# A change to a kernel

A Trainium2 kernel in raw Bass. Each change is traced through the code before it is run; then its result is given, and at the end why.

## The inputs

From the reference program:

~~~python
D_MODEL = 1024
BATCH = 1
SEQ = 256
DEPTH = 2
HEAD_DIM = 64
N_HEADS_GDN = 6
N_HEADS_DSW = 6
N_HEADS_SB = 4
D_GDN = N_HEADS_GDN * HEAD_DIM
D_DSW = N_HEADS_DSW * HEAD_DIM
D_SB = N_HEADS_SB * HEAD_DIM
D_MIX = D_GDN + D_DSW + D_SB
CONV_WIDTH = 4
GDN_CHUNK = 64
DSW_CONFIGS = ((128, 1), (512, 4), (2048, 16))
SB_BLOCK = 128
D_FF = 2816
N_EXPERTS = 8
TOP_K = 2
MOE_D_FF = 3584
PLE_DIM = 256
N_DENSE = (DEPTH + 1) // 2
N_MOE = DEPTH // 2
RMS_EPS = 1e-6
IN_SPLITS = (D_GDN,) * 4 + (N_HEADS_GDN,) * 2 + (D_DSW,) * 3 + (D_SB,) * 3
D_IN = 4 * D_GDN + 2 * N_HEADS_GDN + 3 * D_DSW + 3 * D_SB
kernel_name = 'hybrid_gdn_dilated_stickbreaking_moe'
F32 = jnp.float32
_drawn_inputs = setup_inputs
def setup_inputs(seed: int = 0) -> dict:
    key = jax.random.key(seed)
    ks = jax.random.split(key, 24)
    def nrm(k, shape, scale):
        return scale * jax.random.normal(k, shape, F32)
    dt = jnp.exp(jax.random.uniform(ks[6], (DEPTH, N_HEADS_GDN), F32, math.log(1e-3), math.log(1e-1)))
    return {
        'x': nrm(ks[0], (BATCH, SEQ, D_MODEL), 1.0),
        'p': nrm(ks[1], (DEPTH, BATCH, SEQ, PLE_DIM), 1.0),
        'attn_norm_w': 1.0 + nrm(ks[2], (DEPTH, D_MODEL), 0.02),
        'w_in': nrm(ks[3], (DEPTH, D_MODEL, D_IN), D_MODEL ** -0.5),
        'conv_w': nrm(ks[4], (DEPTH, CONV_WIDTH, 3 * D_GDN), CONV_WIDTH ** -0.5),
        'a_log': jnp.log(jax.random.uniform(ks[5], (DEPTH, N_HEADS_GDN), F32, 1.0, 16.0)),
        'dt_bias': dt + jnp.log(-jnp.expm1(-dt)),
        'gdn_norm_w': 1.0 + nrm(ks[7], (DEPTH, HEAD_DIM), 0.02),
        'dsw_norm_w': 1.0 + nrm(ks[8], (DEPTH, HEAD_DIM), 0.02),
        'sb_norm_w': 1.0 + nrm(ks[9], (DEPTH, HEAD_DIM), 0.02),
        'w_out': nrm(ks[10], (DEPTH, D_MIX, D_MODEL), D_MIX ** -0.5),
        'ffn_norm_w': 1.0 + nrm(ks[11], (DEPTH, D_MODEL), 0.02),
        'ffn_w1': nrm(ks[12], (N_DENSE, D_MODEL, D_FF), D_MODEL ** -0.5),
        'ffn_w3': nrm(ks[13], (N_DENSE, D_MODEL, D_FF), D_MODEL ** -0.5),
        'ffn_w2': nrm(ks[14], (N_DENSE, D_FF, D_MODEL), D_FF ** -0.5),
        'router_w': nrm(ks[15], (N_MOE, D_MODEL, N_EXPERTS), D_MODEL ** -0.5),
        'moe_w1': nrm(ks[16], (N_MOE, N_EXPERTS, D_MODEL, MOE_D_FF), D_MODEL ** -0.5),
        'moe_w3': nrm(ks[17], (N_MOE, N_EXPERTS, D_MODEL, MOE_D_FF), D_MODEL ** -0.5),
        'moe_w2': nrm(ks[18], (N_MOE, N_EXPERTS, MOE_D_FF, D_MODEL), MOE_D_FF ** -0.5),
        'ple_proj': nrm(ks[19], (DEPTH, PLE_DIM, D_MODEL), PLE_DIM ** -0.5),
        'ple_norm_w': 1.0 + nrm(ks[20], (DEPTH, D_MODEL), 0.02),
        'ple_gate': nrm(ks[21], (DEPTH, D_MODEL, D_MODEL), D_MODEL ** -0.5),
        'final_norm_w': 1.0 + nrm(ks[22], (D_MODEL,), 0.02),
    }
def setup_inputs(seed=0):
    import zlib
    import numpy as np
    out = dict(_drawn_inputs(seed))
    spreads = {}
    factors = {'gdn_norm_w': 18.714,
     'dsw_norm_w': 8.245,
     'sb_norm_w': 9.881,
     'ple_norm_w': 200.0,
     'final_norm_w': 22.621,
     'ffn_norm_w': 4.719}
    for name, (base, spread) in spreads.items():
        noise = np.random.default_rng([zlib.crc32(name.encode()), seed]).standard_normal(out[name].shape)
        drawn = base * np.exp(spread * noise) if base else spread * noise
        out[name] = jnp.asarray(drawn.astype(out[name].dtype))
    for name, factor in factors.items():
        out[name] = (out[name] * factor).astype(out[name].dtype)
    return out
~~~

## The kernel

This version passes the check below. Parts that the changes do not touch are left out, as marked.

~~~python
from contextlib import ExitStack
import numpy as np
import concourse.bass as bass
from concourse import mybir
ALU = mybir.AluOpType
ACT = mybir.ActivationFunctionType
F32 = mybir.dt.float32
F32R = mybir.dt.float32r
I32 = mybir.dt.int32
AX_X = mybir.AxisListType.X
P = 128
T, D = 256, 1024
NB = T // P
# ... lines 14 to 21 left out
NE, TOPK, MFF = 8, 2, 3584
NJ = MFF // 512
# ... lines 24 to 29 left out
MORE = T * TOPK // (P + 1)
NI = NE + MORE + 1
# ... lines 32 to 36 left out
HEAD_PARTS = ((DG, HW, 0), (0, HG, NB * HW), (DG + DW, HS, NB * (HW + HG)))
OUT_CHUNKS = (3, 4, 5, 0, 1, 2, 6, 7)
NLEV = 7
# ... lines 40 to 43 left out
        self.sem, self.k = sem, 0
    def up(self):
        self.k += 1
        return 1
# ... lines 48 to 50 left out
class Tiles:
    def __init__(self):
        self.at, self.filled, self.drained, self.last, self.phase = {}, 0, {"v": 0, "a": 0}, {}, "before"
    def add(self, key, bank, who):
        self.filled += 1
        for w in who:
            self.drained[w] += 1
        before = self.last.get(bank)
        self.at[key] = dict(bank=bank, filled=self.filled, before=before, phase=self.phase,
                            back=int(self.phase == "after" and before["phase"] == "round"),
                            drained={w: self.drained[w] for w in who})
        self.last[bank] = self.at[key]
    def drain(self, key, who):
        for w in who:
            self.drained[w] += 1
        self.at[key]["drained"] = {w: self.drained[w] for w in who}
# ... lines 67 to 83 left out
    def add(key, who):
        t.add(key, n[0] % 8, who)
        n[0] += 1
# ... lines 87 to 107 left out
    for kind in ("KK", "QK"):
# ... lines 109 to 124 left out
    for key, who in (("W0", "v"), ("CS", "v"), ("S", "a"), ("CS", "v"), ("KS0", "v"), ("KS1", "v"), ("CS", "v"),
                     ("QS0", "a"), ("QS1", "a"), ("CS", "v"), ("W1", "v"), ("O0", "a"), ("O1", "v")):
# ... lines 127 to 137 left out
def ple_tiles(t, L):
# ... lines 139 to 142 left out
    for m in range(2):
        for b in range(NB):
            t.drain(("PP", L, b, m), "v")
# ... lines 146 to 148 left out
def gather_tiles(t, when):
    t.add(("GA", when, 0), 2, "av")
    t.add(("GA", when, 1), 3, "av")
def round_tiles(t, last):
    ph = "last" if last else "each"
# ... lines 154 to 161 stand in the diff
        t.add(("A", ph, 0), 0, "a")
    for m in range(2):
# ... lines 164 to 173 stand in the diff
    norm_tiles(t, 1)
    for f in range(NF):
        t.add(("H", f), f % 4, "av")
# ... lines 177 to 181 left out
    norm_tiles(t, 4)
    t.add(("LG",), 4, "a")
    t.add(("LT",), 6, "v")
# ... lines 185 to 191 stand in the diff
    round_tiles(t, False)
    per_fill = t.filled - t.base_filled
    per_drain = {w: t.drained[w] - t.base[w] for w in "va"}
    for tile in t.at.values():
        if tile["phase"] == "round" and tile["before"]["phase"] == "before":
            tile["before"], tile["back"] = t.last[tile["bank"]], 1
    t.filled, t.drained, t.phase = t.base_filled, dict(t.base), "after"
# ... lines 199 to 201 left out
def plan_loads(tiles):
    order, until, turn = [], {}, {}
    early = [0]
    def add(key, tile, signal=False, behind=None):
        order.append(key)
        if signal:
            early[0] += 1
            until[key] = ("signal", early[0])
        else:
            until[key] = ("tile", tile)
        turn[key] = tiles.at[behind or tile]["filled"]
# ... lines 213 to 230 left out
    def group(ph, j, kinds="AB"):
        for kind in kinds:
# ... lines 233 to 247 left out
    before, signals = len(order), early[0]
    rest_of_item("each")
    each = order[before:]
# ... lines 251 to 254 left out
    last = len(order) - before
    ple_loads(add, 1)
    after = order[before:]
    return dict(before=order[:before], each=each, after=after, last=last, until=until, turn=turn,
                per_signal=per_signal)
def expert_place(key):
    kind, _, j, half = key
# ... lines 262 to 267 left out
        add(("PG", L, m, 1), ("PG", L, 1, m))
CONSTS = {}
# ... lines 270 to 276 stand in the diff
def shape_constants():
    c = np.zeros((P, NCONST), np.float32)
    i = np.arange(P)
    def put(name, value):
        a, w = CONSTS[name]
        c[:, a:a + w] = np.asarray(value, np.float32).reshape(-1, w)
# ... lines 283 to 287 left out
    put("slots", np.tile(i, (P, 1)))
# ... lines 289 to 297 left out
    put("mult", m)
    b = i[:, None] < i[None, :]
    put("earlier", np.concatenate([b, np.ones((P, P)), b], 1))
    put("lower8", np.tile((np.arange(NE)[None, :] < np.arange(NE)[:, None]).reshape(1, -1), (P, 1)))
# ... lines 302 to 307 stand in the diff
COL_ROUTER = COL_CONV + DEPTH * CQ * CONV
NCOL = COL_ROUTER + KC * NE
# ... lines 310 to 312 left out
def build(nc, x, stream, experts, columns, rows, final_w, consts, out):
# ... lines 314 to 316 left out
    in_round, after = plan["before"] + plan["each"], plan["before"] + plan["after"]
# ... lines 318 to 321 left out
    with ExitStack() as ctx:
        def sb(name, shape, dt=F32):
            return ctx.enter_context(nc.sbuf_tensor(name, shape, dt))
        def sem(name):
            return ctx.enter_context(nc.semaphore(name))
# ... lines 327 to 335 left out
        hn = sb("hn", [P, NB, D])
        with nc.sbuf_tensor("attn", [P, 2 * KC * T], F32) as attn:
            pass
        xh = sb("xh", [P, KC * T], F32R)
        xl = sb("xl", [P, KC * T], F32R)
        gh = sb("gh", [P, 2, T], F32R)
# ... lines 342 to 347 stand in the diff
        off, place = 0, {}
        for k, w in sizes.items():
            place[k] = (off, w)
# ... lines 351 to 355 left out
        def cc(name, start=0, width=None):
            a, w = CONSTS[name]
            return cst[:, a + start:a + start + (w - start if width is None else width)]
        def col(n):
            return cols[:, n:n + 1]
        ident, ones = cc("ident"), cc("ones")
# ... lines 362 to 371 left out
        dec, mt, xt, xi = area("dec"), area("mt"), area("xt"), area("xi")
# ... lines 373 to 383 left out
        def part(start, width):
            return work[:, start:start + width]
# ... lines 386 to 392 left out
        pick = part(4096, 256).rearrange("p (b s) -> p b s", b=NB)
        pickg = part(4352, 256).rearrange("p (b s) -> p b s", b=NB)
        back = part(4608, 256)
        logits = part(4608, 256)[0:NE]
        ysb = part(4864, 1024)
        R0 = 5888
# ... lines 399 to 402 left out
        oidx = part(R0 + 28, 8)
        rank = part(R0 + 36, 16).rearrange("p (b e) -> p b e", b=NB)
        sel = part(R0 + 52, 16).rearrange("p (b e) -> p b e", b=NB)
        gate = part(R0 + 68, 16).rearrange("p (b e) -> p b e", b=NB)
        exl = part(R0 + 84, 16).rearrange("p (b e) -> p b e", b=NB)
        cum = part(R0 + 100, 24)
        pos1 = part(R0 + 124, 16).rearrange("p (b e) -> p b e", b=NB)
        tabf = part(R0 + 140, 8)
# ... lines 411 to 419 stand in the diff
        s_in, s_small, s_cst = sem("x_landed"), sem("small_inputs_landed"), sem("constants_landed")
        s_fw = sem("final_weight_landed")
        s_land = [sem(f"weights_landed_{i}") for i in range(RING)]
        s_fill = sem("psum_filled")
        s_used = sem("weights_used_within_a_tile")
        s_hi, s_lo = sem("weights_upper_part_ready"), sem("weights_split")
        s_free = {"v": sem("psum_drained_by_vector"), "a": sem("psum_drained_by_scalar")}
# ... lines 427 to 429 left out
        s_hn = {"v": sem("hn_block1_ready"), "a": sem("hn_block0_ready")}
# ... lines 431 to 441 left out
        s_ple = sem("ple_added")
        s_ffg = sem("dense_product_split")
# ... lines 444 to 449 stand in the diff
        def through(count, it, per):
            return count if it is None else it * per + count
        def filled(eng, key, it=None, back=0):
            eng.wait_ge(s_fill, through(tiles.at[key]["filled"] - back * per_fill, it, per_fill))
        def drained(eng, key, who, it=None, back=0):
            eng.wait_ge(s_free[who], through(tiles.at[key]["drained"][who] - back * per_drain[who], it, per_drain[who]))
# ... lines 456 to 465 left out
                now = tiles.at[key]["filled"]
# ... lines 467 to 470 left out
        def split_upper(n, it):
            nc.scalar.wait_ge(s_land[n % RING], through(16 * (n // RING + 1), it, 16 * laps))
            nc.scalar.copy(whi[:, n % RING, :], raw[:, n % RING, :]).then_inc(s_hi, 1)
        def split_lower(n, it):
            nc.vector.wait_ge(s_hi, through(n + 1, it, per_load))
            nc.vector.tensor_tensor(wlo[:, n % RING, :], raw[:, n % RING, :], whi[:, n % RING, :].bitcast(F32),
                                    ALU.subtract).then_inc(s_lo, 1)
        def ready(eng, key, it=None):
            eng.wait_ge(s_lo, through(load_at[key] + 1, it, per_load))
# ... lines 480 to 489 left out
        def _(sp):
# ... lines 491 to 494 left out
            def load(src, order, n, it=None):
                if n >= RING:
# ... lines 497 to 499 left out
                    else:
                        sp.wait_ge(s_used, through(what, it, per_signal))
# ... lines 502 to 516 left out
            sp.wait_ge(s_tab, 1)
# ... lines 518 to 535 left out
        def _(pool):
# ... lines 537 to 552 left out
            def mixers(L):
# ... lines 554 to 561 left out
                for lev in range(NLEV):
                    if lev == NLEV - 1:
                        head_rstd(L, 0)
                    for g in range(GS):
# ... lines 566 to 572 left out
                        m = cc("levels", lev * P, P).unsqueeze(1).broadcast_to([P, 3, P])
                        nc.gpsimd.tensor_tensor(cm[:, GW * g:GW * g + GW].rearrange("p (s i) -> p s i", s=3),
                                                mt[:, GW * g:GW * g + GW].rearrange("p (s i) -> p s i", s=3),
# ... lines 576 to 588 stand in the diff
            if occ in (1, 4):
                drained(eng, ("WO", occ // 3, b, 1), "v")
# ... lines 591 to 597 stand in the diff
        def _(act):
            st = Count(s_astep)
            split = Split(split_upper)
            def norm(occ, items=None):
# ... lines 602 to 612 left out
                nc.scalar.activation(hn[:, 0, :], h[:, 0, :], ACT.Copy,
                                     scale=area("rstd", 0, 1)).then_inc(s_hn["a"], 1)
# ... lines 615 to 634 left out
            def mixers(L):
# ... lines 636 to 721 left out
                nc.scalar.copy(s1, bank(("S", L), 0, 192)).then_inc(s_free["a"], 1)
# ... lines 723 to 733 left out
                nc.scalar.copy(o[:, 0, 0:DG], bank(("O0", L), 0, DG)).then_inc(s_free["a"], 1)
# ... lines 735 to 737 left out
                for c in range(4):
                    filled(act, ("OT", L, c))
                    nc.scalar.copy(xh[:, 512 * c:512 * c + 512], bank(("OT", L, c))).then_inc(s_free["a"], 1)
# ... lines 741 to 762 left out
            nc.scalar.copy(rh, cols[:, COL_ROUTER:NCOL]).then_inc(s_router, 1)
# ... lines 764 to 769 left out
            nc.scalar.copy(logits, bank(("LG",), 0, T)[0:NE]).then_inc(s_free["a"], 1)
# ... lines 771 to 773 left out
            def gathered(when, it):
                if when == "each":
                    filled(act, ("B", when, NJ - 1), it)
                for half in range(2):
                    filled(act, ("GA", when, half), it)
                    for q in range(4):
                        k = 4 * half + q
# ... lines 781 to 789 stand in the diff
                nc.scalar.activation(ms[j % 2], bank(key), ACT.Silu).then_inc(s_free["a"], 1)
            def turned(ph, j, it):
                filled(act, ("TT", ph, j), it)
                nc.scalar.copy(mTh[j % 2], bank(("TT", ph, j))).then_inc(s_free["a"], 1)
            def rest_of_item(ph, it):
                for j in range(1, NJ):
                    if j > 2:
                        drained(act, ("B", ph, j - 2), "v", it)
                    elif j == 2:
                        drained(act, ("B", "each", 0), "v", it, 1)
# ... lines 800 to 802 left out
                    if j < NJ - 1:
                        split.behind(("B", ph, j), it)
# ... lines 805 to 810 stand in the diff
                    drained(act, ("B", ph, NJ - 1), "v", it)
                    silu(ph, 0, it)
# ... lines 813 to 829 stand in the diff
            items = act.value_load(table[0:1, MORE + 3:MORE + 4], min_val=NE - 1, max_val=NE - 1 + MORE)
            split.in_round()
            with act.Fori(0, items) as i:
                rest_of_item("each", i)
# ... lines 834 to 839 left out
        def _(dve):
            st = Count(s_vstep)
            split = Split(split_lower)
            def step():
                dve.wait_ge(st.sem, st.n)
            def norm(occ, items=None):
                dve.wait_ge(s_rstd, occ + 1)
                nc.vector.tensor_scalar(hn[:, 1, :], h[:, 1, :], area("rstd", 1, 1), None, ALU.mult).then_inc(s_hn["v"], 1)
# ... lines 848 to 856 left out
            def lower_part(key, hi, lo, it=None):
                drained(dve, key, "a", it)
                nc.vector.tensor_tensor(lo, bank(key), hi.bitcast(F32), ALU.subtract).then_inc(s_free["v"], 1)
# ... lines 860 to 886 left out
            def decays(L):
# ... lines 888 to 891 left out
                nc.vector.tensor_tensor(area("gx", 6, 6), area("gc", 12, 6), area("gc", 0, 6),
                                        ALU.subtract).then_inc(st.sem, st.up())
# ... lines 894 to 930 left out
            def delta(L):
# ... lines 932 to 979 left out
                        nc.vector.tensor_tensor(prob[:, k, :], prob[:, k, :], cc("mult"), ALU.mult).then_inc(s_dpr, 1)
# ... lines 981 to 1002 left out
                for lev in range(1, NLEV):
                    for g in range(GS):
                        at = slice(GW * g, GW * g + GW)
                        last = lev == NLEV - 1
# ... lines 1007 to 1060 left out
            def head_columns(n):
                first, count, _ = HEAD_PARTS[n]
# ... lines 1063 to 1090 left out
            def add_to_residual(key, b, m, it=None):
                filled(dve, key, it)
                v = h[:, b, 512 * m:512 * m + 512]
                nc.vector.tensor_tensor(v, v, bank(key), ALU.add).then_inc(s_free["v"], 1)
# ... lines 1095 to 1111 left out
                            ins = nc.vector.tensor_copy(att[:, c - CQ, :], bank(("I", L, t), T * (c % 2), T))
# ... lines 1113 to 1149 left out
            for f in range(NF):
# ... lines 1151 to 1157 left out
                nc.vector.tensor_tensor(gl[:, f % 2, :], ffp[f % 2], gh[:, f % 2, :].bitcast(F32),
                                        ALU.subtract).then_inc(s_ffg, 1)
# ... lines 1160 to 1165 left out
            nc.vector.tensor_tensor(rl, cols[:, COL_ROUTER:NCOL], rh.bitcast(F32), ALU.subtract).then_inc(s_router, 1)
            split.behind(("Y2", 1, 1))
            ple(0)
# ... lines 1169 to 1181 stand in the diff
            nc.vector.tensor_reduce(top, lg, AX_X, ALU.max).then_inc(st.sem, st.up())
            other = [lg[:, b, :].unsqueeze(1).broadcast_to([P, NE, NE]) for b in range(NB)]
            own = [lg[:, b, :].unsqueeze(2).broadcast_to([P, NE, NE]) for b in range(NB)]
            lower8 = cc("lower8").rearrange("p (e f) -> p e f", e=NE)
            for b in range(NB):
                nc.vector.tensor_tensor(pairs[0][:, b], other[b], own[b], ALU.is_gt).then_inc(st.sem, st.up())
# ... lines 1188 to 1191 left out
            nc.vector.tensor_tensor(exl, lg, top.unsqueeze(2).broadcast_to([P, NB, NE]), ALU.subtract).then_inc(s_lsub, 1)
# ... lines 1193 to 1196 left out
            nc.vector.tensor_reduce(rank, pairs[0], AX_X, ALU.add).then_inc(st.sem, st.up())
            step()
            nc.vector.tensor_scalar(sel, rank, TOPK - 0.5, None, ALU.is_lt).then_inc(s_sel, 1)
            dve.wait_ge(s_sel, 1)
            dve.wait_ge(s_lex, 1)
            nc.vector.tensor_tensor(exl, exl, sel, ALU.mult).then_inc(st.sem, st.up())
            step()
            nc.vector.tensor_reduce(den, exl, AX_X, ALU.add).then_inc(st.sem, st.up())
# ... lines 1205 to 1212 left out
            nc.vector.tensor_tensor(pos1, cum[:, 0:16].rearrange("p (b e) -> p b e", b=NB), sel,
                                    ALU.mult).then_inc(st.sem, st.up())
            step()
# ... lines 1216 to 1222 stand in the diff
                                    ALU.mult).then_inc(st.sem, st.up())
            step()
            nc.vector.tensor_reduce(oidx, pairs[0][:, 0], AX_X, ALU.add).then_inc(st.sem, st.up())
            step()
            shape = [P, MORE + 1, NE]
            nc.vector.tensor_tensor(osel, oidx.unsqueeze(1).broadcast_to(shape), cc("item").unsqueeze(2).broadcast_to(shape),
                                    ALU.is_equal).then_inc(st.sem, st.up())
            step()
            nc.vector.tensor_tensor(osel, osel, over.unsqueeze(1).broadcast_to(shape), ALU.mult).then_inc(st.sem, st.up())
# ... lines 1232 to 1237 left out
            nc.vector.tensor_tensor(oprd[:, 4], osel, cc("expert").unsqueeze(1).broadcast_to(shape),
                                    ALU.mult).then_inc(st.sem, st.up())
            nc.vector.tensor_reduce(tabf[:, MORE + 2:MORE + 3], over, AX_X, ALU.add).then_inc(st.sem, st.up())
            step()
            nc.vector.tensor_reduce(posi[:, :, NE:NI], oprd[:, 0:2], AX_X, ALU.add).then_inc(st.sem, st.up())
            nc.vector.tensor_reduce(gati[:, :, NE:NI], oprd[:, 2:4], AX_X, ALU.add).then_inc(st.sem, st.up())
            nc.vector.tensor_reduce(tabf[:, 1:MORE + 2], oprd[:, 4], AX_X, ALU.add).then_inc(st.sem, st.up())
            nc.vector.tensor_scalar(tabf[:, 0:1], tabf[:, MORE + 2:MORE + 3], 0.0, NE - 1.0, ALU.mult,
                                    ALU.add).then_inc(st.sem, st.up())
            nc.vector.tensor_scalar(tabf[:, MORE + 3:MORE + 4], tabf[:, MORE + 2:MORE + 3], NE - 1.0, None,
                                    ALU.add).then_inc(st.sem, st.up())
            step()
            nc.vector.tensor_scalar(posi[:, :, NE:NI], posi[:, :, NE:NI], -1.0 - P, None,
# ... lines 1251 to 1256 stand in the diff
                    for q in range(4):
                        k = 4 * half + q
                        ins = nc.vector.scalar_tensor_tensor(out=xl[:, P * k:P * k + P], in0=bank(("GA", when, half), P * q, P),
# ... lines 1260 to 1269 left out
            def rest_of_item(ph, it):
                for j in range(1, NJ):
                    turned(ph, j - 1, it)
                    split.behind(("A", ph, j), it)
# ... lines 1274 to 1279 stand in the diff
                turned(ph, NJ - 1, it)
                if ph == "each":
                    split.behind(("B", ph, NJ - 1), it)
                    split.behind(("A", ph, 0), it)
                    split.behind(("YY", ph, 1), it)
# ... lines 1285 to 1295 stand in the diff
            product("first", 0, None)
            split.behind(("B", "first", 0))
            dve.wait_ge(s_tab, 1)
# ... lines 1299 to 1308 stand in the diff
            dve.wait_ge(s_rstd, 7)
            dve.wait_ge(s_fw, 16)
# ... lines 1311 to 1314 left out
        def _(pe):
            def opened(key, it=None):
                before = tiles.at[key]["before"]
                if before is None:
                    return
                back = tiles.at[key]["back"]
                for who, count in before["drained"].items():
                    pe.wait_ge(s_free[who], through(count - back * per_drain[who], it, per_drain[who]))
            def norm(occ, items=None):
                for c in range(4):
                    opened(("T", occ, c), items)
                    if c == 0:
                        pe.wait_ge(s_hn["a"], occ + 1)
                        pe.wait_ge(s_hn["v"], occ + 1)
# ... lines 1329 to 1331 left out
                    ins.then_inc(s_fill, 1)
# ... lines 1333 to 1342 left out
            def both_blocks(keys, name, width, items=None, turned=None):
                for half in range(2):
                    ready(pe, name + (half,), items)
                    for b, key in enumerate(keys):
# ... lines 1347 to 1354 left out
                        if half:
                            ins.then_inc(s_fill, 1)
# ... lines 1357 to 1559 left out
            def ple(L, items=None):
                ready(pe, ("PP", L), items)
                for m in range(2):
                    for b in range(NB):
# ... lines 1564 to 1568 left out
                        ins.then_inc(s_fill, 1)
# ... lines 1570 to 1576 left out
            def dense_down(f):
                pe.wait_ge(s_ffg, f + 1)
                ready(pe, ("w2", f // 2))
                for m in range(2):
                    for b in range(NB):
# ... lines 1582 to 1585 left out
                        if f == NF - 1:
                            ins.then_inc(s_fill, 1)
                if f % 2 and f < NF - 1:
                    ins.then_inc(s_used, 1)
            for f in range(NF):
# ... lines 1591 to 1597 left out
                ins.then_inc(s_fill, 1)
# ... lines 1599 to 1610 left out
            ins.then_inc(s_fill, 1)
# ... lines 1612 to 1615 left out
            ins.then_inc(s_fill, 1)
            opened(("POS",))
            pe.wait_ge(s_sel, 1)
            pe.matmul(bank(("POS",), 0, NE), cc("upto"), sel[:, 0, :], start=True, stop=True)
            for start in (NE, 2 * NE):
                pe.matmul(bank(("POS",), start, NE), ones, sel[:, 0, :], start=True, stop=False)
# ... lines 1622 to 1642 stand in the diff
                opened(key, it)
                for half in range(2):
                    ready(pe, key + (half,), it)
                    for q in range(4):
                        k = 4 * half + q
                        ins = product(bank(key), x_part(P * k, P), weights(key + (half,), 512 * q, 512), k == 0, k == KC - 1)
                    ins.then_inc(s_fill if half else s_used, 1)
            def turn(ph, j, it):
# ... lines 1651 to 1653 left out
                ins.then_inc(s_fill, 1)
            def down(ph, j, it):
# ... lines 1656 to 1659 left out
                for half in range(2):
                    ready(pe, ("C", ph, j, half), it)
                    for m in range(2):
# ... lines 1663 to 1667 left out
                        if j == NJ - 1 and half:
                            ins.then_inc(s_fill, 1)
                    if j < NJ - 1 or half == 0:
                        ins.then_inc(s_used, 1)
            def rest_of_item(ph, it):
                for j in range(1, NJ):
                    up("A", ph, j, it)
                    if j == 1:
                        drained(pe, ("B", "each", 0), "v", it, 1)
# ... lines 1677 to 1684 stand in the diff
                turn(ph, NJ - 1, it)
                if ph == "each":
                    drained(pe, ("GA", ph, 1), "v", it)
                    up("A", ph, 0, it)
# ... lines 1689 to 1707 stand in the diff
            pe.wait_ge(s_tab, 1)
            items = pe.value_load(table[0:1, MORE + 3:MORE + 4], min_val=NE - 1, max_val=NE - 1 + MORE)
            with pe.Fori(0, items) as i:
# ... lines 1711 to 1735 left out
        kind = key[0]
# ... lines 1737 to 1744 left out
        if kind in ("WO", "PG"):
# ... lines 1746 to 1760 left out
    for key in plan["each"]:
        n, (kind, _, j, half) = expert_place(key), key
# ... lines 1763 to 1788 left out
~~~

## The check

Each version is built for the chip and then run in the instruction-level simulator with its race detector on. The run must end, and the outputs must be finite and agree with the reference within bounds. A version can fail by a data race, a semaphore race, a deadlock, NaN or inf, wrong values, a read of memory that it has not written, or a refusal by the build. The simulator fills memory that was never written with NaN and refuses most reads of bytes that still belong to an earlier tile. The race detector takes semaphore waits and drains, with what follows from them, as order. Queue order serves between TensorE's matmuls and transposes, except in the row-tile case below; on another engine it does not order a compute instruction's write after an earlier compute instruction's read, whatever the distance. It also counts as data races, when nothing orders them, two engines on one PSUM bank and 32-partition quadrant, reads included; two matmuls from different row tiles of one tiling mode into one bank and quadrant; and two Pool instructions in which different Q7 cores both read or both write the same 16 partitions, the cores being counted from each operand's start partition. A wait on an engine's compute instruction covers its earlier compute instructions. Most reads of SBUF or PSUM bytes last written under another tensor's name are refused, padding included.

## Change 1, to the kernel above

~~~diff
--- before.py
+++ after.py
@@ -154,8 +154,11 @@
     for j in range(1, NJ):
         t.add(("A", ph, j), 2 * (j % 2), "a")
         t.add(("TT", ph, j - 1), 6 + (j - 1) % 2, "av")
-        if j == NJ - 1 and not last:
-            gather_tiles(t, ph)
+        if j == NJ - 1:
+            if last:
+                t.add(("GT",), 2, "a")
+            else:
+                gather_tiles(t, ph)
         t.add(("B", ph, j), 2 * (j % 2) + 1, "v")
     t.add(("TT", ph, NJ - 1), 6 + (NJ - 1) % 2, "av")
     if not last:
@@ -164,10 +167,9 @@
         t.add(("YY", ph, m), 4 + m, "a")
     if not last:
         t.add(("B", ph, 0), 1, "v")
-    for m, b, bank in ((0, 0, 2), (0, 1, 6), (1, 0, 7), (1, 1, 3)):
-        t.add(("SC", ph, b, m), bank, "v")
-    if not last:
-        t.add(("GT", ph), 0, "a")
+    if last:
+        for m, b, bank in ((0, 0, 2), (0, 1, 6), (1, 0, 7), (1, 1, 3)):
+            t.add(("SC", b, m), bank, "v")
 def plan_tiles():
     t = Tiles()
     mixer_tiles(t, 0)
@@ -185,7 +187,6 @@
     t.add(("POS",), 5, "v")
     gather_tiles(t, "first")
     t.add(("A", "first", 0), 0, "a")
-    t.add(("GT", "first"), 6, "a")
     t.add(("B", "first", 0), 1, "v")
     t.base_filled, t.base = t.filled, dict(t.drained)
     t.phase = "round"
@@ -270,7 +271,7 @@
 _at = 0
 for _name, _w in (("ident", P), ("ones", P), ("upto", P), ("from", P), ("headsum", P), ("slots", P),
                   ("levels", NLEV * P), ("dist", 384), ("mult", 384), ("earlier", 384), ("lower8", NE * NE),
-                  ("expert", NE), ("item", MORE + 1), ("eps", 1)):
+                  ("expert", NE), ("item", MORE + 1), ("eps", 1), ("token", NB)):
     CONSTS[_name] = (_at, _w)
     _at += _w
 NCONST = _at
@@ -302,6 +303,7 @@
     put("expert", np.tile(np.arange(NE), (P, 1)))
     put("item", np.tile(np.arange(MORE + 1), (P, 1)))
     put("eps", np.full((P, 1), EPS))
+    put("token", i[:, None] + P * np.arange(NB)[None, :])
     return c
 COL_NORM = lambda occ: occ * KC
 COL_CONV = 3 * DEPTH * KC
@@ -342,6 +344,14 @@
         gl = sb("gl", [P, 2, T], F32R)
         rh, rl = gh[:, 0, 0:KC * NE], gl[:, 0, 0:KC * NE]
         table = sb("table", [1, 8], I32)
+        token = sb("token", [P, NB], I32)
+        to_slot = sb("to_slot", [P, NB * TOPK], I32)
+        to_y = sb("to_y", [P, NB * TOPK], I32)
+        slot_token = sb("slot_token", [P, NI], I32)
+        now_token = sb("now_token", [P, 1], I32)
+        x_rows = nc.dram_tensor("x_rows", (T, D), F32, kind="Internal").ap()
+        y_rows = nc.dram_tensor("y_rows", (1 + NI * P, D), F32, kind="Internal").ap()
+        slots_dram = nc.dram_tensor("slots_dram", (P * NI, 1), I32, kind="Internal").ap()
         sizes = dict(xc=CQ * (T + 3) + 1, qkv=CQ * T, att=CA * T, z=NB * DG, dva=NB * HW * (HD + 1), sva=NB * DS,
                      dec=1536, mt=1536, xt=1536, xi=1536, ab=24, em=30, lnp=12, beta=12, g=12, gc=18, xa=12,
                      e1=24, gx=12, eg=12, ss=64, rs=68, rstd=2, nm=12, rden=12)
@@ -411,9 +421,24 @@
         posi = part(R0 + 148, NB * NI).rearrange("p (b i) -> p b i", b=NB)
         gati = part(R0 + 148 + NB * NI, NB * NI).rearrange("p (b i) -> p b i", b=NB)
         pairs = [part(R0 + 200 + 128 * i, 128).rearrange("p (b e f) -> p b e f", b=NB, e=NE) for i in range(2)]
-        osel = part(R0 + 456, (MORE + 1) * NE).rearrange("p (r e) -> p r e", e=NE)
-        oprd = part(R0 + 456 + 32, 5 * (MORE + 1) * NE).rearrange("p (a r e) -> p a r e", a=5, e=NE)
-        assert R0 + 456 + 192 <= place["z"][0]
+        osel = part(R0 + 460, (MORE + 1) * NE).rearrange("p (r e) -> p r e", e=NE)
+        oprd = part(R0 + 460 + 32, 5 * (MORE + 1) * NE).rearrange("p (a r e) -> p a r e", a=5, e=NE)
+        ranked = part(R0 + 460 + 192, TOPK * 16).rearrange("p (k b e) -> p k b e", k=TOPK, b=NB)
+        item_of = part(R0 + 460 + 224, 16).rearrange("p (b e) -> p b e", b=NB)
+        past = part(R0 + 460 + 240, 16).rearrange("p (b e) -> p b e", b=NB)
+        moved = part(R0 + 460 + 256, NE)
+        chosen = part(R0 + 460 + 264, 6 * 16).rearrange("p (a k b e) -> p a k b e", a=3, k=TOPK, b=NB)
+        of_rank = part(R0 + 460 + 360, 12).rearrange("p (a k b) -> p a k b", a=3, k=TOPK)
+        slot_row = part(R0 + 460 + 372, 4)
+        y_row = part(R0 + 460 + 376, 4)
+        y_kept = part(R0 + 460 + 380, 4)
+        y_limit = part(R0 + 460 + 384, 1)
+        assert R0 + 460 + 385 <= place["z"][0]
+        rest = part(place["xt"][0], 3 * D)
+        yg = [rest[:, D * i:D * i + D] for i in range(3)] + [part(place["z"][0], D)]
+        xg = hn[:, 0, :]
+        nil = part(place["mt"][0], D)
+        row_gate = part(R0 + 200 + 256, NB * TOPK)
         f0 = place["dec"][0]
         finw = part(f0, D)
         res = part(f0 + D, NB * D).rearrange("p (b c) -> p b c", b=NB)
@@ -444,6 +469,10 @@
         s_router = sem("router_weights_split")
         s_lsub, s_lex = sem("router_logits_shifted"), sem("router_exponentials_ready")
         s_sel, s_tab, s_pick = sem("experts_selected"), sem("item_table_ready"), sem("item_selection_ready")
+        s_nil, s_zero = sem("zeros_ready"), sem("tables_zeroed")
+        s_xrow, s_rows, s_slot = sem("normalised_rows_written"), sem("row_numbers_ready"), sem("slots_written")
+        s_stok = sem("slot_tokens_landed")
+        s_xg, s_yw, s_yg = sem("item_rows_landed"), sem("item_results_written"), sem("earlier_results_landed")
         s_res = sem("result_ready")
         def bank(key, start=0, width=512):
             return ps[:, tiles.at[key]["bank"], start:start + width]
@@ -576,13 +605,60 @@
                                                 m, ALU.mult).then_inc(s_cm, 1)
                 head_rstd(L, 1)
                 head_rstd(L, 2)
+            def zeros():
+                nc.gpsimd.memset(slot_token[:, :], 0).then_inc(s_nil, 1)
+                nc.gpsimd.memset(nil, 0.0).then_inc(s_nil, 1)
+                pool.wait_ge(s_nil, 2)
+                pool.dma_start(slots_dram.rearrange("(p i) c -> p (i c)", p=P), slot_token[:, :]).then_inc(s_zero, 16)
+                pool.dma_start(y_rows[0:1, :], nil[0:1, :]).then_inc(s_yw, 16)
+                pool.dma_start(y_rows[1 + P * (NE - 1):, :].rearrange("(i p) c -> p i c", p=P),
+                               nil.unsqueeze(1).broadcast_to([P, NI - NE + 1, D])).then_inc(s_zero, 16)
+                pool.wait_ge(s_zero, 32)
+                pool.wait_ge(s_yw, 16)
+            def slots():
+                pool.wait_ge(s_rows, 2)
+                for b in range(NB):
+                    for k in range(TOPK):
+                        n = NB * k + b
+                        pool.indirect_dma_start(slots_dram, bass.IndirectOffsetOnAxis(ap=to_slot[:, n:n + 1], axis=0),
+                                                token[:, b:b + 1], None).then_inc(s_slot, 16)
+                pool.wait_ge(s_slot, 16 * NB * TOPK)
+                pool.dma_start(slot_token[:, :], slots_dram.rearrange("(p i) c -> p (i c)", p=P)).then_inc(s_stok, 16)
+                pool.wait_ge(s_stok, 16)
+            def item_rows(it):
+                filled(pool, ("GA", "each", 1), it, 1)
+                nc.gpsimd.tensor_copy(now_token[:, :], slot_token[:, bass.ds(it + 1, 1)])
+                pool.drain()
+                pool.indirect_dma_start(xg, None, x_rows, bass.IndirectOffsetOnAxis(ap=now_token[:, 0:1], axis=0)).then_inc(
+                    s_xg, 16)
+            def item_results(it):
+                drained(pool, ("YY", "each", 1), "a", it)
+                pool.dma_start(y_rows[bass.ds(it * P + 1, P), :], ysb).then_inc(s_yw, 16)
+                pool.wait_ge(s_yw, it * 16 + 32)
+            def earlier_results():
+                for n in range(NB * TOPK):
+                    pool.indirect_dma_start(yg[n], None, y_rows,
+                                            bass.IndirectOffsetOnAxis(ap=to_y[:, n:n + 1], axis=0)).then_inc(s_yg, 16)
             nc.gpsimd.memset(area("rs", 32, 32), -0.5).then_inc(st.sem, st.up())
             pool.wait_ge(st.sem, st.n)
             mixers(0)
             rstd(1)
+            zeros()
             rstd(2)
             mixers(1)
             rstd(4)
+            for who in "av":
+                pool.wait_ge(s_hn[who], 5)
+            pool.dma_start(x_rows.rearrange("(b p) c -> p b c", p=P), hn[:, :, :]).then_inc(s_xrow, 16)
+            slots()
+            pool.wait_ge(s_xrow, 16)
+            filled(pool, ("GA", "first", 1))
+            pool.wait_ge(s_tab, 1)
+            items = pool.value_load(table[0:1, MORE + 3:MORE + 4], min_val=NE - 1, max_val=NE - 1 + MORE)
+            with pool.Fori(0, items) as i:
+                item_rows(i)
+                item_results(i)
+            earlier_results()
             rstd(5)
             rstd(6)
         def residual_ready(eng, occ, b, items):
@@ -591,7 +667,7 @@
             elif occ == 2:
                 drained(eng, ("Y2", b, 1), "v")
             elif occ == 5:
-                drained(eng, ("SC", "last", b, 1), "v", items)
+                drained(eng, ("SC", b, 1), "v", items)
             elif occ in (3, 6):
                 eng.wait_ge(s_ple, 4 * (occ // 3) - 1 + b)
         @block.scalar
@@ -781,9 +857,9 @@
                         ins = nc.scalar.activation(xh[:, P * k:P * k + P], bank(("GA", when, half), P * q, P), ACT.Copy,
                                                    scale=col(COL_NORM(4) + k))
                     ins.then_inc(s_free["a"], 1)
-            def scatter_matrix(when, it):
-                filled(act, ("GT", when), it)
-                nc.scalar.copy(back, bank(("GT", when), 0, T)).then_inc(s_free["a"], 1)
+            def scatter_matrix(it):
+                filled(act, ("GT",), it)
+                nc.scalar.copy(back, bank(("GT",), 0, T)).then_inc(s_free["a"], 1)
             def silu(ph, j, it):
                 key = ("A", ph, j)
                 filled(act, key, it)
@@ -805,6 +881,8 @@
                 if ph == "each":
                     gathered(ph, it)
                     split.behind(("B", ph, NJ - 1), it, most=2)
+                else:
+                    scatter_matrix(it)
                 turned(ph, NJ - 1, it)
                 if ph == "each":
                     split.behind(("B", ph, NJ - 1), it)
@@ -813,17 +891,16 @@
                     split.behind(("A", ph, 0), it)
                 else:
                     split.behind(("B", ph, NJ - 1), it)
+                act.wait_ge(s_yw, through(16, it, 16))
                 for m in range(2):
                     filled(act, ("YY", ph, m), it)
                     nc.scalar.copy(ysb[:, 512 * m:512 * m + 512], bank(("YY", ph, m))).then_inc(s_free["a"], 1)
                 if ph == "each":
                     split.behind(("YY", ph, 1), it)
-                    scatter_matrix(ph, it)
                     split.behind(("B", ph, 0), it)
             gathered("first", None)
             silu("first", 0, None)
             split.behind(("A", "first", 0))
-            scatter_matrix("first", None)
             split.behind(("B", "first", 0))
             drained(act, ("B", "first", 0), "v")
             act.wait_ge(s_tab, 1)
@@ -1169,13 +1246,53 @@
             mixers(1)
             norm(4)
             split.behind(("WO", 1, 1, 1))
-            def selection(i):
+            def first_selection():
                 for b in range(NB):
-                    p = posi[:, b, bass.ds(i, 1)] if not isinstance(i, int) else posi[:, b, i:i + 1]
-                    g = gati[:, b, bass.ds(i, 1)] if not isinstance(i, int) else gati[:, b, i:i + 1]
-                    nc.vector.tensor_scalar(pick[:, b, :], cc("slots"), p, None, ALU.is_equal)
-                    ins = nc.vector.tensor_scalar(pickg[:, b, :], cc("slots"), p, g, ALU.is_equal, ALU.mult)
+                    ins = nc.vector.tensor_scalar(pick[:, b, :], cc("slots"), posi[:, b, 0:1], None, ALU.is_equal)
                 ins.then_inc(s_pick, 1)
+            def last_selection(i):
+                for b in range(NB):
+                    ins = nc.vector.tensor_scalar(pickg[:, b, :], cc("slots"), posi[:, b, bass.ds(i, 1)],
+                                                  gati[:, b, bass.ds(i, 1)], ALU.is_equal, ALU.mult)
+                ins.then_inc(s_pick, 1)
+            def row_numbers():
+                nc.vector.tensor_copy(token[:, :], cc("token")).then_inc(st.sem, st.up())
+                nc.vector.tensor_scalar(ranked[:, 0], rank, 0.5, None, ALU.is_lt).then_inc(st.sem, st.up())
+                nc.vector.tensor_scalar(past, pos1, P + 0.5, None, ALU.is_gt).then_inc(st.sem, st.up())
+                nc.vector.scalar_tensor_tensor(out=moved, in0=oidx, scalar=float(NE), in1=cc("expert"), op0=ALU.add,
+                                               op1=ALU.subtract).then_inc(st.sem, st.up())
+                step()
+                nc.vector.tensor_tensor(ranked[:, 1], sel, ranked[:, 0], ALU.subtract).then_inc(st.sem, st.up())
+                nc.vector.tensor_tensor(item_of, past, moved.unsqueeze(1).broadcast_to([P, NB, NE]),
+                                        ALU.mult).then_inc(st.sem, st.up())
+                nc.vector.scalar_tensor_tensor(out=past, in0=past, scalar=-float(P), in1=pos1, op0=ALU.mult,
+                                               op1=ALU.add).then_inc(st.sem, st.up())
+                step()
+                nc.vector.tensor_tensor(item_of, item_of, cc("expert").unsqueeze(1).broadcast_to([P, NB, NE]),
+                                        ALU.add).then_inc(st.sem, st.up())
+                step()
+                for k in range(TOPK):
+                    nc.vector.tensor_tensor(chosen[:, 0, k], ranked[:, k], item_of, ALU.mult).then_inc(st.sem, st.up())
+                    nc.vector.tensor_tensor(chosen[:, 1, k], ranked[:, k], past, ALU.mult).then_inc(st.sem, st.up())
+                    nc.vector.tensor_tensor(chosen[:, 2, k], ranked[:, k], gate, ALU.mult).then_inc(st.sem, st.up())
+                step()
+                for a in range(3):
+                    nc.vector.tensor_reduce(of_rank[:, a], chosen[:, a], AX_X, ALU.add).then_inc(st.sem, st.up())
+                nc.vector.tensor_scalar(y_limit, tabf[:, MORE + 3:MORE + 4], -0.5, None, ALU.add).then_inc(st.sem, st.up())
+                step()
+                item, place_in, g = (of_rank[:, a].rearrange("p k b -> p (k b)") for a in range(3))
+                nc.vector.tensor_copy(row_gate, g).then_inc(st.sem, st.up())
+                nc.vector.scalar_tensor_tensor(out=slot_row, in0=place_in, scalar=float(NI), in1=item, op0=ALU.mult,
+                                               op1=ALU.add).then_inc(st.sem, st.up())
+                nc.vector.scalar_tensor_tensor(out=y_row, in0=item, scalar=float(P), in1=place_in, op0=ALU.mult,
+                                               op1=ALU.add).then_inc(st.sem, st.up())
+                nc.vector.tensor_scalar(y_kept, item, y_limit, None, ALU.is_lt).then_inc(st.sem, st.up())
+                step()
+                nc.vector.tensor_scalar(slot_row, slot_row, -float(NI), None, ALU.add).then_inc(st.sem, st.up())
+                nc.vector.tensor_tensor(y_row, y_row, y_kept, ALU.mult).then_inc(st.sem, st.up())
+                step()
+                nc.vector.tensor_copy(to_slot[:, :], slot_row).then_inc(s_rows, 1)
+                nc.vector.tensor_copy(to_y[:, :], y_row).then_inc(s_rows, 1)
             filled(dve, ("LT",))
             nc.vector.tensor_copy(lg, bank(("LT",), 0, 16).rearrange("p (b e) -> p b e", b=NB)).then_inc(s_free["v"], 1)
             drained(dve, ("LT",), "v")
@@ -1216,7 +1333,7 @@
             nc.vector.tensor_scalar(posi[:, :, 0:NE], pos1, -1.0, None, ALU.add).then_inc(st.sem, st.up())
             nc.vector.tensor_copy(gati[:, :, 0:NE], gate).then_inc(st.sem, st.up())
             step()
-            selection(0)
+            first_selection()
             nc.vector.tensor_scalar(over, cum[:, 16:24], P + 0.5, None, ALU.is_gt).then_inc(st.sem, st.up())
             step()
             nc.vector.tensor_tensor(pairs[0][:, 0], over.unsqueeze(1).broadcast_to([P, NE, NE]), lower8,
@@ -1251,6 +1368,12 @@
                                     ALU.add).then_inc(st.sem, st.up())
             nc.vector.tensor_copy(table[0:1, 0:MORE + 4], tabf[0:1, 0:MORE + 4]).then_inc(s_tab, 1)
             step()
+            row_numbers()
+            def earlier_result(n):
+                dve.wait_ge(s_yg, 16 * (n + 1))
+                v = h[:, n % NB, :]
+                nc.vector.scalar_tensor_tensor(out=v, in0=yg[n], scalar=row_gate[:, n:n + 1], in1=v, op0=ALU.mult,
+                                               op1=ALU.add).then_inc(st.sem, st.up())
             def gathered(when, it):
                 for half in range(2):
                     drained(dve, ("GA", when, half), "a", it)
@@ -1274,6 +1397,10 @@
                     product(ph, j, it)
                     if j < NJ - 1:
                         split.behind(("B", ph, j), it)
+                    if ph == "last" and 2 <= j < 2 + NB * TOPK:
+                        if j == 4:
+                            step()
+                        earlier_result(j - 2)
                 if ph == "each":
                     gathered(ph, it)
                     split.behind(("B", ph, NJ - 1), it, most=2)
@@ -1285,11 +1412,13 @@
                     product(ph, 0, it)
                 else:
                     split.behind(("B", ph, NJ - 1), it)
-                for m in range(2):
-                    for b in range(NB):
-                        add_to_residual(("SC", ph, b, m), b, m, it)
                 if ph == "each":
                     split.behind(("B", ph, 0), it)
+                else:
+                    step()
+                    for m in range(2):
+                        for b in range(NB):
+                            add_to_residual(("SC", b, m), b, m, it)
             gathered("first", None)
             split.behind(("LG",))
             split.behind(("A", "first", 0))
@@ -1299,10 +1428,9 @@
             items = dve.value_load(table[0:1, MORE + 3:MORE + 4], min_val=NE - 1, max_val=NE - 1 + MORE)
             split.in_round()
             with dve.Fori(0, items) as i:
-                filled(dve, ("GT", "each"), i, 1)
-                selection(i + 1)
                 rest_of_item("each", i)
             split.after()
+            last_selection(items)
             rest_of_item("last", items)
             norm(5, items)
             ple(1, items)
@@ -1622,21 +1750,31 @@
                 ins = pe.matmul(bank(("POS",), start, NE), cc("upto") if start == NE else ones, sel[:, 1, :], start=False,
                                 stop=True)
             ins.then_inc(s_fill, 1)
-            def gather(when, it, number):
-                pe.wait_ge(s_pick, number)
+            def first_gather():
+                pe.wait_ge(s_pick, 1)
                 for half in range(2):
-                    key = ("GA", when, half)
-                    opened(key, it)
+                    key = ("GA", "first", half)
+                    opened(key)
                     for q in range(4):
                         k = 4 * half + q
                         for b in range(NB):
                             ins = pe.matmul(bank(key, P * q, P), hn[:, b, P * k:P * k + P], pick[:, b, :], start=(b == 0),
                                             stop=(b == NB - 1))
                     ins.then_inc(s_fill, 1)
-            def scatter_matrix(when, it):
-                opened(("GT", when), it)
+            def gather(it):
+                pe.wait_ge(s_xg, through(16, it, 16))
+                for half in range(2):
+                    key = ("GA", "each", half)
+                    opened(key, it)
+                    for q in range(4):
+                        k = 4 * half + q
+                        ins = pe.transpose(bank(key, P * q, P), xg[:, P * k:P * k + P], ident)
+                    ins.then_inc(s_fill, 1)
+            def scatter_matrix(it):
+                pe.wait_ge(s_pick, 2)
+                opened(("GT",), it)
                 for b in range(NB):
-                    ins = pe.transpose(bank(("GT", when), P * b, P), pickg[:, b, :], ident)
+                    ins = pe.transpose(bank(("GT",), P * b, P), pickg[:, b, :], ident)
                 ins.then_inc(s_fill, 1)
             def up(kind, ph, j, it):
                 key = (kind, ph, j)
@@ -1677,8 +1815,11 @@
                     else:
                         drained(pe, ("B", ph, j - 1), "v", it)
                     turn(ph, j - 1, it)
-                    if j == NJ - 1 and ph == "each":
-                        gather(ph, it, it + 2)
+                    if j == NJ - 1:
+                        if ph == "each":
+                            gather(it)
+                        else:
+                            scatter_matrix(it)
                     up("B", ph, j, it)
                     down(ph, j - 1, it)
                 drained(pe, ("B", ph, NJ - 1), "v", it)
@@ -1689,19 +1830,17 @@
                 down(ph, NJ - 1, it)
                 if ph == "each":
                     up("B", ph, 0, it)
-                drained(pe, ("GT", "each"), "a", it, 1)
+                    return
+                drained(pe, ("GT",), "a", it)
                 for m in range(2):
                     drained(pe, ("YY", ph, m), "a", it)
                     for b in range(NB):
-                        opened(("SC", ph, b, m), it)
-                        pe.matmul(bank(("SC", ph, b, m)), back[:, P * b:P * b + P], ysb[:, 512 * m:512 * m + 512], start=True,
+                        opened(("SC", b, m), it)
+                        pe.matmul(bank(("SC", b, m)), back[:, P * b:P * b + P], ysb[:, 512 * m:512 * m + 512], start=True,
                                   stop=True).then_inc(s_fill, 1)
-                if ph == "each":
-                    scatter_matrix(ph, it)
-            gather("first", None, 1)
+            first_gather()
             drained(pe, ("GA", "first", 1), "v")
             up("A", "first", 0, None)
-            scatter_matrix("first", None)
             up("B", "first", 0, None)
             for who in "va":
                 pe.wait_ge(s_free[who], tiles.base[who])
~~~

### Trace

**Step 1. Hunks in order.**
- `round_tiles`: the last round gets `("GT",)` in bank 2 before its last B. Four SC tiles exist only for the last round, and per-round GT and SC go.
- `plan_tiles`: `("GT", "first")` in bank 6 goes.
- Constants: `token`, NB wide.
- Buffers: `token`, `to_slot`, `to_y`, `slot_token`, `now_token`, and DRAM `x_rows`, `y_rows`, `slots_dram`.
- Work area: `osel` moves from 456 to 460; new `ranked`, `item_of`, `past`, `moved`, `chosen`, `of_rank`, `slot_row`, `y_row`, `y_kept`, `y_limit`, `yg`, `nil`, `row_gate`; `xg` is a view of `hn`.
- Semaphores: `s_nil` through `s_yg`.
- Pool: zeroing, slot scatter, per-item row gather, result write, four final gathers.
- Scalar: `scatter_matrix` in the last item only, and a wait on `s_yw` before `ysb`.
- Vector: `row_numbers`, `earlier_result`, the two selections, SC adds only at the end.
- TensorE: `gather` by transposes of `xg`, one `scatter_matrix`, an early return for "each".

**Step 2. PSUM order.** With NJ = 7, the last round at j = 6 plans A6 (bank 0), TT5 (bank 7), GT (bank 2), B6 (bank 1), then TT6 (bank 6). TensorE issues up A, `turn(ph, 5)`, `scatter_matrix`, up B, which agrees. GT follows A5 in bank 2, and `opened(("GT",), it)` waits for that drain. The SC banks 2, 6, 7, 3 follow GT, TT6, TT5, B5, each guarded by `opened`. The fill and drain totals lose the same tiles that the engines lose. The counts agree.

**Step 3. Space and operands.** `row_gate` occupies R0+456 to R0+460, just after `pairs` ends at 200+256 = 456. `osel` 32 plus `oprd` 160 gives 192, `ranked` 32 gives 224, `item_of` 16 gives 240, `past` 16 gives 256, `moved` 8 gives 264, `chosen` 96 gives 360, `of_rank` 12 gives 372. No two overlap, and the assert covers the end. The new tensors add tens of bytes per partition. The integer buffers are filled by converting copies on Vector, and Pool touches SBUF only. The offset of `slot_token[:, bass.ds(it + 1, 1)]` is at most 10 of 12.

**Step 4. Row arithmetic.** MORE = 512 // 129 = 3, so NI = 12. `pos1` is one-based. A token at `pos1` = 130 has `past` = 1, `moved` = oidx + 8 - e, so its item is oidx + 8 and its place is 2. `slot_row` = place*12 + item - 12 matches the `(p i)` view. `y_row` = item*128 + place matches the write at `it * P + 1`, and items from `items` upward go to row 0, which is zero. The zeroed tail runs from row 897 to 1536, five blocks of 128, as NI - NE + 1 = 5 says. The formulas are right if each instruction sees its intended operands.

**Step 5. `zeros` between the mixers.** Two memsets, `pool.wait_ge(s_nil, 2)`, then three DMAs, two on `s_zero` and one on `s_yw`, followed by waits for 32 and 16. `nil` sits on the `mt` area. Pool signals `rstd(2)` only after those waits, and layer 1's mixers come after it. The reads of `mt` in layer 0 precede `rstd(1)` through the WO drains. This closes apart from omitted lines inside the mixers.

**Step 6. `row_numbers`, instruction by instruction.** The first group writes `token`, `ranked[:, 0]`, `past`, `moved`, and `step()` waits for all of them. The second group is:
- `ranked[:, 1]` from `sel` and `ranked[:, 0]`;
- `nc.vector.tensor_tensor(item_of, past, moved...` which reads `past`;
- `nc.vector.scalar_tensor_tensor(out=past, in0=past, scalar=-float(P), in1=pos1` which writes `past`.

Is the write of `past` ordered after the preceding instruction's read? Both sit on Vector. The first increments `st.sem`, but the next `step()` stands after the write, not between the two. No other wait or drain separates them. The check states that queue order on an engine other than TensorE does not order a write after an earlier read. The pair covers the same 16 elements on all 128 partitions. This is an unordered read and write, met on every run, because `row_numbers()` is called unconditionally.

The in-place reading of `past` by the writing instruction itself is harmless; the fault is with the neighbour before it.

**Step 7. The rest of `row_numbers`.** `item_of` is updated in place after a step. `chosen` is written, stepped, reduced, stepped. `slot_row` and `y_row` are each rewritten by their own single reader, after a step. `y_limit` is read after a step. No second pair of this kind appears.

**Step 8. The item loop.** For it = 0, Pool has already waited for `("GA", "first", 1)`, so `xg` over `hn[:, 0, :]` is free, and `s_xrow` covers the DMA out of `hn`. `gather(0)` waits for `s_xg` at 16. Scalar waits `s_yw` at 16 for it = 0, at 32 for it = 1, and at 16*items + 16 in the last item, which is Pool's completed write of the previous `ysb`. `now_token` is rewritten only after `item_results`, whose YY drain follows TensorE's wait on `s_xg`. These waits suffice.

**Step 9. `earlier_results`.** Four indirect DMAs go out together with `.then_inc(s_yg, 16)`, while Vector waits `16 * (n + 1)` and consumes `yg[n]`. The Trainium skill's DMA page says that with two DMAs in flight on one semaphore, later DMAs' early engine completions can fill the count. So the wait for 16 can be met by mixed increments, a second weakness, a semaphore one. It comes after the loop, well after step 6. The four slot scatters also share `s_slot`, but their wait is for the full 64.

**Step 10. Residual adds.** `earlier_result` for n = 2 reuses block 0 after `step()` at j = 4, and the final `step()` precedes the SC adds. `h` is ordered there.

**Step 11. Weighing.** The unguarded rewrite of `past` is certain and comes first, before the table is used. The shared `s_yg` is possible and later. Space, banks, indices and the loop's semaphores hold. The forecast is that the race detector reports the Vector pair on `past`.

Verdict before the run: it fails with a data race (chance of passing: 6 in 100).

### Result

The version failed with a semaphore race.

~~~text
SemaphoreRace: DVE (I-4747) waits for semaphore $166 earlier_results_landed >= 16, which can be met by Pool (I-1781) (incremented it to 16) and also by Pool (I-1790) (incremented it to 64): on hardware the wait may pass after either.
~~~

## Trying a fix

Step 9 found this: `$166` is `s_yg`, I-4747 is `earlier_result(0)` waiting for 16, and I-1781 and I-1790 are the first and fourth gathers. Pool must wait between gathers, so later increments follow the counted ones. Step 6's neighbouring rewrite of `past` gets a `step()` too.

~~~diff
--- before.py
+++ after.py
@@ -638,4 +638,6 @@
             def earlier_results():
                 for n in range(NB * TOPK):
+                    if n:
+                        pool.wait_ge(s_yg, 16 * n)
                     pool.indirect_dma_start(yg[n], None, y_rows,
                                             bass.IndirectOffsetOnAxis(ap=to_y[:, n:n + 1], axis=0)).then_inc(s_yg, 16)
@@ -1266,4 +1268,5 @@
                 nc.vector.tensor_tensor(item_of, past, moved.unsqueeze(1).broadcast_to([P, NB, NE]),
                                         ALU.mult).then_inc(st.sem, st.up())
+                step()
                 nc.vector.scalar_tensor_tensor(out=past, in0=past, scalar=-float(P), in1=pos1, op0=ALU.mult,
                                                op1=ALU.add).then_inc(st.sem, st.up())
~~~

Gather n starts only after 16n has landed, so each Vector wait can be met only by gathers up to its own. Pool waits here only for its own DMAs, so no cycle arises, and no semaphore or count changes. The added `step()` waits for increments already issued and orders the rewrite of `past` after its read. The remaining risk is a hidden race over the reused work areas, whose other users are partly left out. Chance of passing: 77 in 100.

The patched version passed the check.

The run confirms that waiting between gathers removes the semaphore race; the patched version was not run on a chip. It cures the fault but orders more than needed and gives up the overlap of the four gathers. The cause's "Pool must wait between gathers" is false: one semaphore per gather, or a Vector wait for the full 64 before the first read, would also do. The `step()` before the rewrite of `past` was not tested alone.

## Why change 1 failed

The deciding rule is on the Trainium skill's DMA page: an intermediate count does not tell which bytes have landed, and two DMAs in flight on one semaphore can fill each other's count. Among DMAs that each add 16, an increment that a wait did not count is safe only when ordered after the wait or after the counted increments. Before the change no such gathers existed: results reached `h` through PSUM and `s_fill`. A chip could be harmed too: the page reports stale data on trn2 from this pattern. This kernel itself was not run on a chip.

The trace in hindsight. Step 9 had the real cause, but step 11 called it "possible and later". The code already showed it to be structural: four unwaited DMAs, one semaphore, and partial thresholds 16, 32 and 48. A checker that compares possible incrementers needs no unlucky timing, so "possible" undervalued it. Step 9's contrast with `s_slot`, waited only at its full 64, was correct and remains in the patched version.

Step 11 went wrong in the forecast: it ranked the rewrite of `past`, which step 6 had found, as certain and first, and the run reported something else. The failing run's message does not name that pair, and the patched version separates it by a `step()`, so neither shown run bears out that the checker refuses it. The stated rule on writes after earlier reads pointed that way, so this error was not plainly avoidable.

The recounted figures in steps 3, 4 and 8 hold. Step 3 was wrong, without effect on the result, that the integer buffers are filled by copies on Vector: that holds for `token`, `to_slot` and `to_y`, while `slot_token` is filled by Pool's memset and then a DMA, and `now_token` by Pool's `tensor_copy`.

To carry over. When a change issues several DMAs on one semaphore without waits between them, check that every wait asks for the full total; a wait for part of it, taken as "the first one landed", is a fault even though the DMAs are issued in order, unless the later increments are ordered after that wait or after the increments that it counts.
